# A change to a kernel

A Trainium2 kernel in raw Bass. Each change is traced through the code before it is run; then its result is given, and at the end why.

## The inputs

From the reference program:

~~~python
D_MODEL = 2048
BATCH = 1
SEQ = 256
DEPTH = 1
BRANCH_WIDTH = 1024
N_BRANCHES = 3
BLOCK_Q = 128
NORM_EPS = 1e-6
DA_HEADS = 8
DA_HEAD_DIM = 64
DA_V_DIM = 2 * DA_HEAD_DIM
ML_HEADS = 4
ML_QK_DIM = 128
ML_V_DIM = 256
ML_CONV = 4
ML_CHUNK = 64
ML_QK_WIDTH = 2 * ML_HEADS * ML_QK_DIM
DSA_HEADS = 8
DSA_LATENT = 256
DSA_V_DIM = 128
IDX_HEADS = 16
IDX_DIM = 64
IDX_TOPK_MAX = 256
IN_SPLITS = (
    DA_HEADS * 2 * DA_HEAD_DIM,
    DA_HEADS * 2 * DA_HEAD_DIM,
    DA_HEADS * DA_V_DIM,
    BRANCH_WIDTH,
    ML_QK_WIDTH,
    ML_HEADS * ML_V_DIM,
    2 * ML_HEADS,
    BRANCH_WIDTH,
    BRANCH_WIDTH,
    DSA_HEADS * DSA_LATENT,
    DSA_LATENT,
    IDX_HEADS * IDX_DIM,
    IDX_DIM,
    IDX_HEADS,
    BRANCH_WIDTH,
    N_BRANCHES * D_MODEL,
)
N_IN = sum(IN_SPLITS)
kernel_name = "hybrid_diffattn_mlstm_dsa_gated"
_drawn_inputs = setup_inputs
def setup_inputs(seed: int = 0) -> dict:
    key = jax.random.key(seed)
    ks = jax.random.split(key, 16)
    nrm = jax.random.normal
    f32 = jnp.float32
    x = nrm(ks[0], (BATCH, SEQ, D_MODEL), f32)
    pre_norm_g = 1.0 + 0.02 * nrm(ks[1], (DEPTH, D_MODEL), f32)
    w_in = nrm(ks[2], (DEPTH, D_MODEL, N_IN), f32) * (D_MODEL ** -0.5)
    da_lambda = 0.1 * nrm(ks[3], (DEPTH, 4, DA_HEAD_DIM), f32)
    da_norm_g = 1.0 + 0.02 * nrm(ks[4], (DEPTH, DA_V_DIM), f32)
    ml_conv_w = nrm(ks[5], (DEPTH, ML_CONV, ML_QK_WIDTH), f32) * (ML_CONV ** -0.5)
    ml_conv_b = 0.02 * nrm(ks[6], (DEPTH, ML_QK_WIDTH), f32)
    base = jnp.stack([jnp.zeros((ML_HEADS,), f32), jnp.linspace(3.0, 6.0, ML_HEADS, dtype=f32)])
    ml_gate_b = base[None] + 0.1 * nrm(ks[7], (DEPTH, 2, ML_HEADS), f32)
    ml_norm_g = 1.0 + 0.02 * nrm(ks[8], (DEPTH, ML_V_DIM), f32)
    dsa_kv_norm_g = 1.0 + 0.02 * nrm(ks[9], (DEPTH, DSA_LATENT), f32)
    dsa_ik_norm_g = 1.0 + 0.02 * nrm(ks[10], (DEPTH, IDX_DIM), f32)
    dsa_w_uv = nrm(ks[11], (DEPTH, DSA_HEADS, DSA_LATENT, DSA_V_DIM), f32) * (DSA_LATENT ** -0.5)
    w_branch = nrm(ks[12], (DEPTH, N_BRANCHES, BRANCH_WIDTH, D_MODEL), f32) * (BRANCH_WIDTH ** -0.5)
    w_out = nrm(ks[13], (DEPTH, D_MODEL, D_MODEL), f32) * (D_MODEL ** -0.5)
    post_norm_g = 1.0 + 0.02 * nrm(ks[14], (DEPTH, D_MODEL), f32)
    return {"x": x, "pre_norm_g": pre_norm_g, "w_in": w_in, "da_lambda": da_lambda,
            "da_norm_g": da_norm_g, "ml_conv_w": ml_conv_w, "ml_conv_b": ml_conv_b,
            "ml_gate_b": ml_gate_b, "ml_norm_g": ml_norm_g, "dsa_kv_norm_g": dsa_kv_norm_g,
            "dsa_ik_norm_g": dsa_ik_norm_g, "dsa_w_uv": dsa_w_uv, "w_branch": w_branch,
            "w_out": w_out, "post_norm_g": post_norm_g}
def setup_inputs(seed=0):
    import zlib
    import numpy as np
    out = dict(_drawn_inputs(seed))
    spreads = {}
    factors = {'da_lambda': 8.0,
     'da_norm_g': 4.81,
     'ml_conv_b': 8.0,
     'ml_norm_g': 7.666,
     'dsa_kv_norm_g': 8.0,
     'dsa_ik_norm_g': 3.815,
     'post_norm_g': 3.942}
    for name, (base, spread) in spreads.items():
        noise = np.random.default_rng([zlib.crc32(name.encode()), seed]).standard_normal(out[name].shape)
        drawn = base * np.exp(spread * noise) if base else spread * noise
        out[name] = __import__('jax').numpy.asarray(drawn.astype(out[name].dtype))
    for name, factor in factors.items():
        out[name] = (out[name] * factor).astype(out[name].dtype)
    return out
~~~

## The kernel

This version passes the check below. Parts that the changes do not touch are left out, as marked.

~~~python
import math
from contextlib import ExitStack
import concourse.bass as bass
from concourse import mybir
F32 = mybir.dt.float32
F32R = mybir.dt.float32r
ALU = mybir.AluOpType
ACT = mybir.ActivationFunctionType
AX = mybir.AxisListType
P = 128
D_MODEL = 2048
SEQ = 256
TILES = SEQ // P
# ... lines 14 to 16 left out
BRANCHES = 3
# ... lines 18 to 37 left out
GROUP = 512
UNIT_KT = 2
RING = 4
AHEAD = 4
FULL_UNITS = KT // UNIT_KT
# ... lines 43 to 53 left out
class Part:
    def __init__(self, unit0, group0, turns, units, groups):
        self.unit0, self.group0, self.turns, self.units, self.groups = unit0, group0, turns, units, groups
    def unit(self, i, k):
        return i * self.units + (self.unit0 + k)
    def group(self, i, k):
        return i * self.groups + (self.group0 + k)
    def next(self, turns, units, groups):
        return Part(self.unit0 + self.turns * self.units, self.group0 + self.turns * self.groups,
                    turns, units, groups)
PA0 = Part(0, 0, 1, 2 * FULL_UNITS, 2)
PS = PA0.next(1, FULL_UNITS, 1)
# ... lines 66 to 68 left out
PC = PB.next(4, 2 * FULL_UNITS, 2)
PAIR_UNITS = FULL_UNITS + HALF_UNITS
PP = [PC.next(4, PAIR_UNITS, 2)]
PV = PP[0].next(1, 2, 2)
PP.append(PV.next(4, PAIR_UNITS, 2))
PP.append(PP[1].next(4, PAIR_UNITS, 2))
# ... lines 75 to 80 stand in the diff
    use = (part.unit0 + k) // RING
    small0, small1 = PS.unit0 // RING, PA1.unit0 // RING
    small_uses = min(max(use + 1 - small0, 0), small1 - small0)
    return i * (16 * part.units // RING) + (16 * (use + 1) + 32 * small_uses)
def unit_width(part, k):
    return SMALL if PS.unit0 <= part.unit0 + k < PA1.unit0 else GROUP
class Steps:
    def __init__(self, engine, sem):
        self.engine, self.sem, self.base, self.k, self.per, self.i = engine, sem, 0, 0, 0, 0
# ... lines 90 to 98 left out
def build(nc, x, pre_norm_g, w_in, da_lambda, da_norm_g, ml_conv_w, ml_conv_b, ml_gate_b, ml_norm_g,
          dsa_kv_norm_g, dsa_ik_norm_g, dsa_w_uv, w_branch, w_out, post_norm_g, out):
    with ExitStack() as ctx:
        def sb(name, shape, dt=F32):
            return ctx.enter_context(nc.sbuf_tensor(name, shape, dt))
        def sem(name):
            return ctx.enter_context(nc.semaphore(name))
        xboth = sb("xboth", [P, KT, 2, SEQ], F32R)
        xhi, xlo = xboth[:, :, 0, :], xboth[:, :, 1, :]
        raw = sb("raw", [P, RING, UNIT_KT, GROUP])
        whi = sb("whi", [P, RING, UNIT_KT, GROUP], F32R)
        wlo = sb("wlo", [P, RING, UNIT_KT, GROUP], F32R)
        area0 = sb("area0", [P, TILES, 4096])
# ... lines 112 to 118 left out
        mixed = sb("mixed", [P, TILES, D_MODEL])
        scratch = sb("scratch", [P, 3330])
        small = sb("small", [P, TILES, SMALL])
        ident = sb("ident", [P, P])
# ... lines 123 to 144 left out
        sso, rstdo = tiny[:, 68:76].rearrange("p (t g) -> p t g", t=TILES), tiny[:, 76:78]
# ... lines 146 to 157 left out
        def view(base, at, *shape):
            n = 1
            for s in shape:
                n *= s
            flat = base[:, at:at + n]
            if len(shape) == 2:
                return flat.rearrange("p (a b) -> p a b", a=shape[0])
            if len(shape) == 3:
                return flat.rearrange("p (a b c) -> p a b c", a=shape[0], b=shape[1])
            return flat
# ... lines 168 to 199 left out
        ik_sq = view(area1[:, 1, :], 512, TILES, IDX_DIM)
        ik2 = view(area1[:, 0, :], 512, TILES, 2 * IDX_DIM)
        rows_g = ya_blk[0:KT, 0, 0:P]
        dsa_v = view(area1[:, 0, :], 0, TILES, WIDTH)
        sig = view(area1[:, 1, :], 0, TILES, GROUP)
        prod = view(area1[:, 1, :], 1024, TILES, GROUP)
        room0, room1 = area1[:, 0, 2048:3072], area1[:, 1, 2048:3072]
        iqT = [area0[:, g, 2048:2048 + 4 * SEQ].rearrange("p (j s) -> p j s", j=4) for g in range(2)]
        idx_acc = view(scratch, 2048, 3 * P)
        select = view(scratch, 768, 3 * P)
        idx_relu = view(room1, 0, 2, 3 * P)
        dsa_qT = view(scratch, 2432, 2, SEQ)
        dsa_pT = view(room1, 512, 3 * P)
        dsa_s = view(scratch, 1152, 3 * P)
        dsa_sig = view(scratch, 1536, TILES, P)
# ... lines 215 to 221 stand in the diff
        stream = [[ctx.enter_context(nc.psum_tensor(f"stream{g}{t}", [P, GROUP], F32)) for t in range(TILES)]
                  for g in range(2)]
        M = [ctx.enter_context(nc.psum_tensor(f"mixer{n}", [P, GROUP], F32)) for n in range(4)]
        x_banks = [M[1], M[2], stream[1][0], stream[1][1], M[0], M[1], M[2], M[3]]
        def x_bank(k):
            return {1: M[3], 3: M[0]}.get(k, x_banks[k // 2])
        def out_pair(g):
            return (PP[2].group0 + g) % 2
        iq_group0 = PC.group0 + 2 * IQ_TURN
        iq_banks = [stream[(iq_group0 + j // 2) % 2][j % 2] for j in range(4)]
# ... lines 232 to 236 left out
        raw_landed = [sem(f"raw_landed{n}") for n in range(RING)]
        uv_landed = sem("uv_landed")
        end_landed = sem("end_landed")
        stored = sem("stored")
        whi_ready = sem("whi_ready")
        wlo_ready, pool_split = sem("wlo_ready"), sem("pool_split")
        units_done = sem("units_done")
# ... lines 244 to 272 left out
        gate_tanh, prod_ready, mixed_added, iw_fetched = (sem("gate_tanh"), sem("prod_ready"), sem("mixed_added"),
                                                          sem("iw_fetched"))
        iq_block, iq_taken = sem("iq_block"), sem("iq_taken")
        idx_scores, idx_relu_ready, idx_added = sem("idx_scores"), sem("idx_relu_ready"), sem("idx_added")
        dsa_turned = sem("dsa_turned")
        dsa_qhi_ready, dsa_qlo_ready = sem("dsa_qhi_ready"), sem("dsa_qlo_ready")
        dsa_logits, dsa_negmax, dsa_exp = sem("dsa_logits"), sem("dsa_negmax"), sem("dsa_exp")
# ... lines 280 to 290 stand in the diff
        w_in_d = w_in[0].rearrange("(k p) n -> p k n", p=P)
        w_branch_d = [w_branch[0, b].rearrange("(k p) n -> p k n", p=P) for b in range(BRANCHES)]
        w_out_d = w_out[0].rearrange("(k p) n -> p k n", p=P)
        block = ctx.enter_context(nc.Block())
        @block.sync
        def _(sp):
            def load_group(units, part, i, k0, source, col, ahead=False, waited=False):
                for u in range(units):
                    k = k0 + u
                    slot = (part.unit0 + k) % RING
                    if not (waited and u == 0):
                        sp.wait_ge(wlo_ready, part.unit(i, k) - RING + 1 + (ahead and u == units - 1))
                    sp.dma_start(raw[:, slot, :, :],
                                 source[:, UNIT_KT * u:UNIT_KT * (u + 1), bass.ds(col, GROUP)]
                                 ).then_inc(raw_landed[slot], 16)
            def load_small(u):
                slot = (PS.unit0 + u) % RING
                sp.wait_ge(wlo_ready, PS.unit(0, u) - RING + 1)
                for at, col, n in ((KV0, COL_DSA_KV, DSA_LATENT), (IK0, COL_IK, IDX_DIM + IDX_HEADS),
                                   (IF0, COL_ML_IF, 2 * ML_HEADS)):
                    sp.dma_start(raw[:, slot, :, at:at + n],
                                 w_in_d[:, UNIT_KT * u:UNIT_KT * (u + 1), col:col + n]
                                 ).then_inc(raw_landed[slot], 16)
            def load_x(n):
                part_of_x = slice(X_PIECES[n][0] * X_COLS, X_PIECES[n][1] * X_COLS)
                sp.dma_start(x_sb[:, :, part_of_x], x_d[:, :, part_of_x]).then_inc(x_landed[n], 16)
            def load_first(u, halves=(slice(None),)):
                if u >= RING:
                    sp.wait_ge(wlo_ready, u - RING + 1)
                for j in halves:
                    sp.dma_start(raw[:, u % RING, j, :],
                                 w_in_d[:, UNIT_KT * u:UNIT_KT * (u + 1), COL_A:COL_A + GROUP][:, j, :]
                                 ).then_inc(half_landed[u] if j == 0 else raw_landed[u % RING], 16)
# ... lines 324 to 336 left out
            sp.dma_start(rows[0:32, :], ml_conv_w[0].rearrange("j (b d) -> (j b) d", d=P)).then_inc(rows_landed, 16)
            sp.dma_start(rows[32:40, :], ml_conv_b[0].rearrange("(b d) -> b d", d=P)).then_inc(rows_landed, 16)
            load_group(FULL_UNITS, PA0, 0, FULL_UNITS, w_in_d, COL_A + GROUP)
            for to, of in ((lam_in[:, :, :].rearrange("p a b -> p (a b)"), da_lambda[0].rearrange("a b -> (a b)")),
                           (da_g[:, :], da_norm_g[0]), (ml_g[:, :], ml_norm_g[0]), (kv_g[:, :], dsa_kv_norm_g[0]),
                           (ik_g[:, :], dsa_ik_norm_g[0]), (gate_b[:, :], ml_gate_b[0].rearrange("a b -> (a b)"))):
                sp.dma_start(to, of.partition_broadcast(P)).then_inc(consts_landed, 16)
# ... lines 344 to 350 left out
            for turn0, col in ((0, COL_ML_QKV), (2, COL_ML_OZ)):
                if turn0 == 2:
                    sp.wait_ge(rows_stored, 16)
# ... lines 354 to 366 left out
            for b in range(BRANCHES):
                if b == 1:
                    for g in range(2):
                        slot = (PV.unit0 + g) % RING
                        sp.wait_ge(wlo_ready, PV.unit0 + g - RING + 1)
                        for c in range(2):
                            if c == 1:
                                sp.wait_ge(uv_landed, 16 * (g + 1))
                            sp.dma_start(raw[:, slot, c, :].rearrange("p (h v) -> p h v", v=P),
                                         dsa_w_uv[0, 4 * g:4 * g + 4, c * P:(c + 1) * P].rearrange("h p v -> p h v")
                                         ).then_inc(raw_landed[slot] if c else uv_landed, 16)
                if b == BRANCHES - 1:
                    break
                with sp.Fori(0, PP[b].turns) as i:
                    load_group(FULL_UNITS, PP[b], i, 0, w_in_d, i * GROUP + (COL_GATES + b * D_MODEL), ahead=True)
                    load_group(HALF_UNITS, PP[b], i, FULL_UNITS, w_branch_d[b], i * GROUP, waited=True)
            for i in range(PP[2].turns):
                load_group(FULL_UNITS, PP[2], i, 0, w_in_d, i * GROUP + (COL_GATES + 2 * D_MODEL), ahead=True)
                if i == TILES:
                    sp.dma_start(post_g, post_norm_g[0].partition_broadcast(P)).then_inc(end_landed, 16)
                load_group(HALF_UNITS, PP[2], i, FULL_UNITS, w_branch_d[2], i * GROUP, waited=True)
# ... lines 388 to 399 stand in the diff
        def _(pool):
            steps = Steps(pool, pool_step)
            steps.step(nc.gpsimd.memset(ident[:, :], 0.0))
            nc.gpsimd.affine_select(out=ident[:, :], in_=ident[:, :], compare_op=ALU.not_equal, fill=1.0, base=0,
                                    pattern=[[-1, P]], channel_multiplier=1).then_inc(masks_ready, 1)
# ... lines 405 to 413 left out
            for to, at, n in ((kv_sq, KV0, DSA_LATENT), (ik_sq, IK0, IDX_DIM)):
# ... lines 415 to 420 left out
            with pool.Fori(0, PC.turns) as i:
                pool.wait_ge(units_done, PC.unit(i, 0))
# ... lines 423 to 429 left out
                nc.gpsimd.tensor_copy(guard_h, guard[:, :, bass.ds(i, 1)].rearrange("p t h -> p (t h)")
                                      ).then_inc(ml_fetched, 1)
                pool.wait_ge(ml_exp, i + 1)
                diagonals = ml_E.rearrange("p (c n) -> p c n", n=P)[:, 0:3:2, :]
# ... lines 434 to 439 stand in the diff
            fetch_iw(IW0)
            with pool.Fori(0, IDX_HEADS // 2 - 1) as p:
                pool.wait_ge(idx_added, p * 4 + 5)
                fetch_iw(p * 2 + (IW0 + 2))
            for part, i, k in POOLED:
                n = k + AHEAD
                slot = (part.unit0 + n) % RING
# ... lines 447 to 452 stand in the diff
                n = k + AHEAD
                slot = (part.unit0 + n) % RING
                width = unit_width(part, n)
                act.wait_ge(raw_landed[slot], landed_count(part, i, n))
                if part.unit0 + n >= RING:
                    act.wait_ge(units_done, part.unit(i, n) - RING + 1)
                nc.scalar.activation(whi[:, slot, :, 0:width], raw[:, slot, :, 0:width], ACT.Copy
                                     ).then_inc(whi_ready, 1)
            def take_group(part, i, k_end, bank_pair, to, width=GROUP):
                act.wait_ge(units_done, part.unit(i, k_end))
                for t in range(TILES):
                    nc.scalar.activation(to[t], stream[bank_pair][t][:, 0:width], ACT.Copy, scale=rstdx[:, t:t + 1]
# ... lines 465 to 467 left out
            nc.scalar.activation(cols[:, 40:56], M[0][:, 0:KT], ACT.Copy).then_inc(cols_ready, 1)
            act.wait_ge(cols_ready, 1)
            def x_high(k):
                nc.scalar.activation(xhi[:, k, :], x_bank(k)[:, (k % 2) * SEQ:(k % 2 + 1) * SEQ], ACT.Copy,
                                     scale=cols[:, 40 + k:41 + k]).then_inc(xhi_ready, 1)
            def round_half(u, j):
                act.wait_ge(raw_landed[u] if j else half_landed[u], 16)
# ... lines 475 to 481 left out
            for j in range(UNIT_KT):
                act.wait_ge(x_turned, UNIT_KT + j + 1)
# ... lines 484 to 535 left out
            nc.scalar.activation(cols[:, 0:40], M[3][:, 0:40], ACT.Copy).then_inc(cols_ready, 1)
            act.wait_ge(row_ready, 2)
            nc.scalar.activation(row_c, row_c, ACT.Exp, scale=-1.0).then_inc(row_act, 1)
# ... lines 539 to 546 left out
            for i in range(PB.turns):
                for s in range(2):
                    h = i * 2 + s
                    for u in range(FULL_UNITS):
# ... lines 551 to 553 left out
                        if u == 1:
                            nc.scalar.activation(da_sig, area0[:, :, bass.ds(h * P + 3 * WIDTH, P)], ACT.Tanh,
                                                 scale=0.5).then_inc(da_tz, 1)
# ... lines 557 to 564 left out
                        if u == 6:
                            act.wait_ge(da_aT_psum, h + 1)
                            nc.scalar.activation(da_aT, M[3][:, 0:3 * P], ACT.Copy).then_inc(da_aT_ready, 1)
# ... lines 568 to 570 left out
            def round_ya(b):
                act.wait_ge(ya_turned, b + 1)
                nc.scalar.activation(yhi[:, 2 * b:2 * b + 2, :], ya_T[b % 2], ACT.Copy).then_inc(yhi_ready, 1)
            def mlstm_turn(i, take):
                for v in range(2 * FULL_UNITS):
# ... lines 576 to 581 left out
                    if v == 4:
                        act.wait_ge(ml_conv, i + 1)
                        nc.scalar.activation(ml_sT, ml_cT, ACT.Tanh, scale=0.5).then_inc(ml_ts, 1)
                        act.wait_ge(ml_arg, i * 2 + 2)
                        nc.scalar.activation(ml_E, ml_E, ACT.Exp).then_inc(ml_exp, 1)
                    if v == 11:
                        act.wait_ge(ml_gated, i + 1)
                        nc.scalar.activation(ml_to, area1[:, :, bass.ds(i * ML_V + 2 * WIDTH, ML_V)], ACT.Tanh,
                                             scale=0.5).then_inc(ml_toz, 1)
                        nc.scalar.activation(ml_tz, area1[:, :, bass.ds(i * ML_V + 3 * WIDTH, ML_V)], ACT.Tanh,
                                             scale=0.5).then_inc(ml_toz, 1)
# ... lines 593 to 598 left out
                    if v == 13:
                        if i > 0:
                            act.wait_ge(ml_squared, i * TILES)
                        for t in range(TILES):
                            act.wait_ge(ml_h_ready, i * 2 + t + 3)
                            nc.scalar.activation(ml_sq[:, t, :], area1[:, t, WIDTH + i * ML_V:WIDTH + (i + 1) * ML_V],
                                                 ACT.Square, accum_out=ml_ss[:, i, t:t + 1]).then_inc(ml_squared, 1)
# ... lines 606 to 618 left out
            def gates(part, i, n0):
                act.wait_ge(units_done, part.unit(i, FULL_UNITS))
                act.wait_ge(prod_ready, i * 2 + (2 * n0 + 2))
                for t in range(TILES):
                    nc.scalar.activation(sig[:, t, :], stream[part.group0 % 2][t][:, :], ACT.Tanh,
                                         scale=half_rstdx[:, t:t + 1]).then_inc(gate_tanh, 1)
# ... lines 625 to 641 left out
            nc.scalar.activation(chi[:, :, :], cT, ACT.Copy).then_inc(chi_ready, 1)
# ... lines 643 to 647 left out
            def round_y(b, turned):
                nc.scalar.activation(yhi[:, 2 * b:2 * b + 2, :], turned, ACT.Copy).then_inc(yhi_ready, 1)
# ... lines 650 to 652 left out
            for g in range(2):
                round_unit(PV, 0, g)
                act.wait_ge(units_done, PV.unit0 + g + 1)
                for t in range(TILES):
                    nc.scalar.activation(dsa_v[:, t, g * GROUP:(g + 1) * GROUP], stream[(PV.group0 + g) % 2][t][:, :],
                                         ACT.Copy).then_inc(v_taken, 1)
            act.wait_ge(dsa_turned, 1)
            nc.scalar.activation(dsa_qhi[:, :, :], dsa_qT[:, :, P:], ACT.Copy).then_inc(dsa_qhi_ready, 1)
            for i in range(PP[1].turns):
                for v in range(PAIR_UNITS):
# ... lines 663 to 665 left out
                    if u == 5 and h < DSA_HEADS - 1:
                        act.wait_ge(dsa_logits, h + 1)
                        act.wait_ge(dsa_turned, h + 2)
                        nc.scalar.activation(dsa_qhi[:, :, :], dsa_qT[:, :, P:], ACT.Copy).then_inc(dsa_qhi_ready, 1)
                    if u == 2:
# ... lines 671 to 676 left out
                        nc.scalar.activation(dsa_sig, area0[:, :, bass.ds(h * P + 3 * WIDTH, P)], ACT.Tanh,
                                             scale=0.5).then_inc(dsa_tz, 1)
                    if u == 3:
                        act.wait_ge(dsa_pT_psum, h + 1)
                        nc.scalar.activation(dsa_pT, M[2][:, 0:3 * P], ACT.Copy).then_inc(dsa_pT_ready, 1)
# ... lines 682 to 693 stand in the diff
                    round_unit(PP[2], i, v)
                    if i == 0 and v in (0, 4):
                        for b in range(v // 2, v // 2 + 2):
                            act.wait_ge(y_turned, 4 + b + 1)
                            round_y(b, yc_T[b // 2][:, 2 * (b % 2):2 * (b % 2) + 2, :])
                    if v == FULL_UNITS - 1:
                        gates(PP[2], i, 8)
            for v in range(PAIR_UNITS):
                round_unit(PP[2], PP[2].turns - 1, v)
                if v == FULL_UNITS - 1:
                    gates(PP[2], PP[2].turns - 1, 8)
                if v >= FULL_UNITS - 1:
                    act.wait_ge(units_done, PP[2].unit(PP[2].turns - 1, FULL_UNITS))
                    for b in MERGED_AT[v]:
# ... lines 708 to 732 stand in the diff
            def turn_block(to, of, n):
                p, c = n // 4, n % 4
                return nc.vector.transpose(to[c * 32:(c + 1) * 32, :, :, p * 32:(p + 1) * 32],
                                           of[p * 32:(p + 1) * 32, :, :, c * 32:(c + 1) * 32])
            def split_unit(part, i, k):
                n = k + AHEAD
                slot = (part.unit0 + n) % RING
                width = unit_width(part, n)
                dve.wait_ge(whi_ready, part.unit(i, n) + 1)
                nc.vector.tensor_tensor(wlo[:, slot, :, 0:width], raw[:, slot, :, 0:width],
                                        whi[:, slot, :, 0:width].bitcast(F32), ALU.subtract).then_inc(wlo_ready, 1)
            def split_after_pool(part, i, k):
                n = k + AHEAD
                slot = (part.unit0 + n) % RING
                dve.wait_ge(whi_ready, part.unit(i, n) + 1)
                dve.wait_ge(pool_split, AFTER_POOLED.index((part, i, k)) + 1)
                nc.vector.tensor_tensor(wlo[:, slot, :, :], raw[:, slot, :, :], whi[:, slot, :, :].bitcast(F32),
                                        ALU.subtract).then_inc(wlo_ready, 2)
# ... lines 751 to 757 left out
            nc.vector.memset(spare[7], 0.0).then_inc(gate_tanh, 2)
            nc.vector.memset(spare[8], 0.0).then_inc(prod_ready, 2)
# ... lines 760 to 766 left out
            def split_half(u, j):
                dve.wait_ge(whi_ready if j else half_whi, u + 1)
                nc.vector.tensor_tensor(wlo[:, u, j, :], raw[:, u, j, :], whi[:, u, j, :].bitcast(F32),
                                        ALU.subtract).then_inc(wlo_ready if j else half_wlo, 1)
# ... lines 771 to 788 left out
            nc.vector.tensor_scalar(rstdx, ssx, 1.0 / D_MODEL, EPS, ALU.mult, ALU.add).then_inc(msx_ready, 1)
# ... lines 790 to 853 left out
            def turn_prep(n):
# ... lines 855 to 857 left out
                to, of = slice(c * 32, (c + 1) * 32), slice(p * 32, (p + 1) * 32)
# ... lines 859 to 882 left out
            nc.vector.tensor_tensor(row_c, row_c, row_b, ALU.add).then_inc(row_ready, 1)
# ... lines 884 to 894 left out
            for i in range(PB.turns):
                steps.enter(0, 2 * 7)
                for s in range(2):
                    h = i * 2 + s
                    for u in range(FULL_UNITS):
# ... lines 900 to 910 left out
                        if u == 3 and h == DA_HEADS - 1:
                            dve.wait_ge(rows_squared, 1)
                            for n, to in enumerate((acol, guard)):
                                nc.vector.tensor_copy(to, rows_T[:, n, :, 0:ML_HEADS]).then_inc(cols_spread, 1)
# ... lines 915 to 931 left out
                        if u == 4:
# ... lines 933 to 936 left out
                            for t, a, n in ((0, 0, P), (1, P, 2 * P)):
                                steps.step(nc.vector.tensor_scalar(da_a[:, a:a + n], da_s[:, 0, a:a + n],
                                                                   da_rsum_c[:, 2 * t:2 * t + 1], None, ALU.mult))
                                nc.vector.scalar_tensor_tensor(da_a[:, a:a + n], da_s[:, 1, a:a + n],
                                                               da_rsum_c[:, 2 * t + 1:2 * t + 2], da_a[:, a:a + n],
                                                               ALU.mult, ALU.add).then_inc(da_attn, 1)
# ... lines 943 to 949 left out
            nc.vector.tensor_scalar(da_ss, da_ss, 1.0 / DA_V, EPS, ALU.mult, ALU.add).then_inc(da_ms, 1)
# ... lines 951 to 976 left out
            def take_iq(g):
                for j in range(4):
                    if j < 3:
                        dve.wait_ge(iq_block, 3 * g + j + 1)
                    else:
                        dve.wait_ge(units_done, PC.unit(IQ_TURN, (g + 1) * FULL_UNITS))
                    nc.vector.tensor_reduce(iqT[g][:, j, TOPK:], iq_banks[j][:, 0:2 * LATE].rearrange("p (a s) -> p s a", a=2),
                                            AX.X, ALU.add).then_inc(iq_taken, 1)
                nc.vector.memset(spare[0], 0.0).then_inc(banks_free, TILES)
            def mlstm_turn(i, take):
                for v in range(2 * FULL_UNITS):
# ... lines 988 to 1016 left out
                    if v == 3:
                        nc.vector.tensor_scalar(ml_E[:, 0:SEQ], ml_negM[:, bass.ds(i, 1), :].rearrange("p h s -> p (h s)"),
                                                acol_h[:, 0:1], 0.0, ALU.add, ALU.min).then_inc(ml_arg, 1)
                        nc.vector.tensor_scalar(ml_E[:, SEQ:], ml_negM[:, bass.ds(i, 1), P:].rearrange("p h s -> p (h s)"),
                                                acol_h[:, 1:2], 0.0, ALU.add, ALU.min).then_inc(ml_arg, 1)
# ... lines 1022 to 1056 left out
            nc.vector.tensor_scalar(ml_ss, ml_ss, 1.0 / ML_V, EPS, ALU.mult, ALU.add).then_inc(ml_ms, 1)
# ... lines 1058 to 1065 left out
            def gate_branch(part, i, n0):
                dve.wait_ge(units_done, part.unit(i, PAIR_UNITS))
                dve.wait_ge(gate_tanh, i * 2 + (2 * n0 + 4))
                for t in range(TILES):
                    columns = mixed[:, t, bass.ds(i * GROUP, GROUP)]
                    nc.vector.scalar_tensor_tensor(prod[:, t, :] if n0 else columns, sig[:, t, :], 1.0,
                                                   stream[(part.group0 + 1) % 2][t][:, :], ALU.add, ALU.mult
                                                   ).then_inc(prod_ready, 1)
                if n0:
                    for t in range(TILES):
                        dve.wait_ge(prod_ready, i * 2 + (2 * n0 + t + 3))
                        columns = mixed[:, t, bass.ds(i * GROUP, GROUP)]
                        nc.vector.tensor_tensor(columns, columns, prod[:, t, :], ALU.add).then_inc(mixed_added, 1)
# ... lines 1079 to 1088 left out
            for i in range(IDX_TURNS):
                for v in range(PAIR_UNITS):
# ... lines 1091 to 1104 left out
                    if u == 2:
                        dve.wait_ge(idx_relu_ready, p * 2 + 2)
                        dve.wait_ge(iw_fetched, p + 1)
                        for e in range(2):
                            dve.wait_ge(idx_added, p * 4 + (2 * e + 1))
                            for t, a, n in ((0, 0, P), (1, P, 2 * P)):
                                nc.vector.scalar_tensor_tensor(idx_acc[:, a:a + n], idx_relu[:, e, a:a + n],
                                                               iw_pair[:, t, e:e + 1], idx_acc[:, a:a + n],
                                                               ALU.mult, ALU.add).then_inc(idx_added, 1)
# ... lines 1114 to 1154 left out
            dve.wait_ge(prod_ready, 2 + 2 * PP[0].turns)
# ... lines 1156 to 1220 left out
            def turn_mixed(c, n):
                if n == 0:
                    dve.wait_ge(mixed_added, 2 * (PP[1].turns + c + 1))
                last = turn_block(merged_T[c].rearrange("p k (t s) -> p k t s", t=TILES),
                                  mixed[:, :, c * GROUP:(c + 1) * GROUP].rearrange("p t (k d) -> p k t d", d=P), n)
                if n == 15:
                    last.then_inc(merged_turned, 1)
            dve.wait_ge(mixed_added, 2 * PP[1].turns)
            for i in range(PP[2].turns - 1):
                for v in range(PAIR_UNITS):
                    if (PP[2], i, v) in AFTER_POOLED:
                        split_after_pool(PP[2], i, v)
                    elif (PP[2], i, v) not in POOLED:
                        split_unit(PP[2], i, v)
# ... lines 1235 to 1238 left out
                        for b in range(2 * v - 10, 2 * v - 8):
                            split_y(b, yc_T[b // 2][:, 2 * (b % 2):2 * (b % 2) + 2, :], 8 + b + 1)
                    if i > 0 and v < 8:
                        for n in range(2):
                            turn_mixed(i - 1, 2 * v + n)
# ... lines 1244 to 1251 stand in the diff
                split_unit(PP[2], PP[2].turns - 1, v)
                if v < 8:
                    for n in range(2):
                        turn_mixed(2, 2 * v + n)
                if v >= FULL_UNITS - 1:
                    for b in MERGED_AT[v]:
                        merged_low(b)
            gate_branch(PP[2], PP[2].turns - 1, 8)
            def take_out(g, t):
                columns = slice(g * GROUP, (g + 1) * GROUP)
                dve.wait_ge(out_ss, TILES * g + t + 1)
# ... lines 1263 to 1276 stand in the diff
            steps.step(nc.vector.tensor_reduce(rstdo, sso[:, :, 0:ROW_OUT - 1], AX.X, ALU.add))
            for t in range(TILES):
                nc.vector.tensor_scalar(rstdo[:, t:t + 1], rstdo[:, t:t + 1], 1.0 / D_MODEL, EPS, ALU.mult, ALU.add
                                        ).then_inc(out_ms, 1)
            for t in range(TILES):
                take_out(ROW_OUT - 1, t)
                dve.wait_ge(out_std, t + 1)
# ... lines 1284 to 1290 stand in the diff
                                                   ALU.mult, ALU.add).then_inc(y_dve, 1)
        @block.tensor
        def _(pe):
            def multiply(part, i, k, u, units, bank_pair, left_hi, left_lo, width=GROUP, tiles=range(TILES)):
                slot = (part.unit0 + k) % RING
                pe.wait_ge(wlo_ready, part.unit(i, k) + 1)
                for j in range(UNIT_KT):
                    kt = UNIT_KT * u + j
                    first, final = kt == 0, kt == UNIT_KT * units - 1
                    for t in tiles:
                        to = stream[bank_pair][t][:, 0:width]
                        tokens = slice(t * P, (t + 1) * P)
                        high, low = whi[:, slot, j, 0:width], wlo[:, slot, j, 0:width]
                        nc.tensor.matmul(to, left_hi[:, kt, tokens], high, start=first, stop=False)
                        nc.tensor.matmul(to, left_hi[:, kt, tokens], low, start=False, stop=False)
                        last = nc.tensor.matmul(to, left_lo[:, kt, tokens], high, start=False, stop=final)
                if tiles[-1] == TILES - 1:
                    last.then_inc(units_done, 1)
                elif final:
                    last.then_inc(out_first_done, 1)
            def multiply_early(u, j):
                kt = UNIT_KT * u + j
# ... lines 1313 to 1318 left out
                pe.wait_ge(xhi_ready, kt + 1)
# ... lines 1320 to 1326 left out
                else:
                    pe.wait_ge(xlo_ready, kt + 1)
                    times(xlo, high)
                    pe.wait_ge(wlo_ready if j else half_wlo, u + 1)
                    last = times(xhi, low)
                if j == UNIT_KT - 1:
                    last.then_inc(units_done, 1)
# ... lines 1334 to 1341 left out
            nc.tensor.transpose(M[0][:, 0:KT], rows_g[:, :], ident[0:KT, 0:KT]).then_inc(cols_turned, 1)
            keep_busy(2)
            def turn_x(b):
# ... lines 1345 to 1349 left out
                for j in range(2):
                    if b == 1 and j == 1:
                        pe.wait_ge(cols_ready, 1)
                    for t in range(TILES):
                        kt = 2 * b + j
# ... lines 1355 to 1367 left out
            for u in range(EARLY, FULL_UNITS):
                pe.wait_ge(xlo_ready, UNIT_KT * u + 2)
# ... lines 1370 to 1388 left out
            nc.tensor.transpose(M[3][:, 0:40], rows[:, :], ident[0:40, 0:40]).then_inc(conv_turned, 1)
# ... lines 1390 to 1421 left out
            def project_iq(v, blocks):
                g, u = v // FULL_UNITS, v % FULL_UNITS
                slot = (PC.unit0 + v) % RING
                pe.wait_ge(wlo_ready, PC.unit(IQ_TURN, v) + 1)
                for j in blocks:
# ... lines 1427 to 1433 left out
                    for c in range(UNIT_KT):
                        kt = UNIT_KT * u + c
# ... lines 1436 to 1444 left out
                if 3 in blocks:
                    last.then_inc(units_done, 1)
# ... lines 1447 to 1482 left out
            def gate_units(part, i, v, n0):
                if v == 0:
                    pe.wait_ge(gate_tanh, i * 2 + (2 * n0 + 2))
                multiply(part, i, v, v, FULL_UNITS, part.group0 % 2, xhi, xlo)
            def branch_units(part, i, v, n0, ylo_count):
                if v == FULL_UNITS:
                    pe.wait_ge(prod_ready, i * 2 + (2 * n0 + 2))
# ... lines 1490 to 1520 left out
            pe.wait_ge(gate_tanh, 2 + 2 * PP[0].turns)
            multiply(PV, 0, 0, 0, 1, PV.group0 % 2, chi, clo)
            pe.wait_ge(prod_ready, 2 + 2 * PP[0].turns)
            multiply(PV, 0, 1, 0, 1, (PV.group0 + 1) % 2, chi, clo)
            pe.wait_ge(v_taken, 2)
            with pe.Fori(0, PP[1].turns) as i:
                for v in range(PAIR_UNITS):
# ... lines 1528 to 1533 left out
                    if u == 1:
# ... lines 1535 to 1540 left out
                        for c in range(2):
                            to = M[1][:, P:3 * P]
# ... lines 1543 to 1546 left out
                    if u == 3:
                        pe.wait_ge(dsa_exp, h * 2 + 2)
                        for b in range(3):
                            last = nc.tensor.transpose(M[2][:, b * P:(b + 1) * P], dsa_s[:, b * P:(b + 1) * P],
                                                       ident[:, :])
                        last.then_inc(dsa_pT_psum, 1)
                    if u == 4:
                        pe.wait_ge(v_taken, 4)
                        pe.wait_ge(dsa_pT_ready, h + 1)
                        pe.wait_ge(dsa_y, h * 2 + 1)
                        of_head = bass.ds(h * P, P)
                        nc.tensor.matmul(M[3][:, 0:P], dsa_pT[:, 0:P], dsa_v[:, 0, of_head], start=True, stop=True)
                        for t in range(TILES):
# ... lines 1560 to 1572 stand in the diff
                        gate_units(PP[2], i, v, 8)
                    else:
                        branch_units(PP[2], i, v, 8, 13)
            with pe.Fori(0, PP[2].turns - 1) as i:
                pair_turn(i)
            for v in range(PAIR_UNITS):
                if v < FULL_UNITS:
# ... lines 1580 to 1602 stand in the diff
                             tiles=(t,))
_INS = ["x", "pre_norm_g", "w_in", "da_lambda", "da_norm_g", "ml_conv_w", "ml_conv_b", "ml_gate_b", "ml_norm_g",
        "dsa_kv_norm_g", "dsa_ik_norm_g", "dsa_w_uv", "w_branch", "w_out", "post_norm_g"]
def kernel(**inputs):
    import numpy as np
# ... lines 1608 to 1615 left out
    out = nc.dram_tensor("out_0", (1, SEQ, D_MODEL), F32, kind="ExternalOutput").ap()
# ... lines 1617 to 1619 left out
~~~

## The check

Each version is built for the chip and then run in the instruction-level simulator with its race detector on. The run must end, and the outputs must be finite and agree with the reference within bounds. A version can fail by a data race, a semaphore race, a deadlock, NaN or inf, wrong values, a read of memory that it has not written, or a refusal by the build. The simulator fills memory that was never written with NaN and refuses most reads of bytes that still belong to an earlier tile.

## Change 1, to the kernel above

~~~diff
--- before.py
+++ after.py
@@ -75,6 +75,9 @@
 PO = PP[2].next(1, 4 * FULL_UNITS, 4)
 ALL_UNITS = PO.unit0 + PO.units
 LAST_KEPT = RING
+OUT_UNITS = ([(g, u) for g in range(2) for u in range(6)] + [(g, u) for g in range(2) for u in range(6, FULL_UNITS)]
+             + [(g, u) for g in range(2, 4) for u in range(FULL_UNITS)])
+OUT_TURNED = {k: range(2 * k, 2 * k + 2) for k in range(8)}
 POOLED = [(PP[1], PP[1].turns - 1, v) for v in (7, 9, 11)] + [(PP[2], 0, v) for v in (1, 3, 5)]
 AFTER_POOLED = [(PP[1], PP[1].turns - 1, v) for v in (8, 10)] + [(PP[2], 0, v) for v in (0, 2, 4, 6)]
 def landed_count(part, i, k):
@@ -215,7 +218,7 @@
         yb_T = [view(room0, 0, 4, SEQ), view(scratch, 768, 4, SEQ)]
         yc_T = [view(area0[:, c, :], 2048, 4, SEQ) for c in range(2)]
         MERGED_AT = {7: (0,), 8: (1,), 9: (2, 3), 10: (4,), 11: (5,)}
-        merged_T = [view(area0[:, c // 2, :], 1024 * (c % 2), 4, SEQ) for c in range(3)]
+        merged_T = [view(area0[:, c // 2, :], 1024 * (c % 2), 4, SEQ) for c in range(4)]
         out_sb = area0[:, :, 0:D_MODEL]
         x_again = area0[:, :, D_MODEL:2 * D_MODEL]
         post_g = area1[:, 0, D_MODEL:2 * D_MODEL]
@@ -280,11 +283,12 @@
         dsa_pT_psum, dsa_pT_ready = sem("dsa_pT_psum"), sem("dsa_pT_ready")
         chi_ready, clo_ready, v_taken = sem("chi_ready"), sem("clo_ready"), sem("v_taken")
         dsa_out, dsa_y, dsa_tz = sem("dsa_out"), sem("dsa_y"), sem("dsa_tz")
-        merged_turned, merged_psum = sem("merged_turned"), sem("merged_psum")
+        merged_turned = sem("merged_turned")
         merged_hi, merged_lo = sem("merged_hi"), sem("merged_lo")
         out_taken, out_ss, out_ms, out_std = sem("out_taken"), sem("out_ss"), sem("out_ms"), sem("out_std")
         rstdo_ready = sem("rstdo_ready")
         out_first_done, y_dve = sem("out_first_done"), sem("y_dve")
+        y_scaled, y_pool = sem("y_scaled"), sem("y_pool")
         ROW_OUT = D_MODEL // GROUP
         x_d = x[0].rearrange("(t p) d -> p t d", p=P)
         out_d = out[0].rearrange("(t p) d -> p t d", p=P)
@@ -388,12 +392,16 @@
                 if i < TILES:
                     sp.wait_ge(ylo_ready, 13)
                     sp.dma_start(x_again[:, i, :], x_d[:, i, :]).then_inc(end_landed, 16)
-            for g in range(ROW_OUT):
-                load_group(FULL_UNITS, PO, 0, g * FULL_UNITS, w_out_d, g * GROUP)
+            for k, (g, u) in enumerate(OUT_UNITS):
+                slot = (PO.unit0 + k) % RING
+                sp.wait_ge(wlo_ready, PO.unit(0, k) - RING + 1)
+                sp.dma_start(raw[:, slot, :, :],
+                             w_out_d[:, UNIT_KT * u:UNIT_KT * (u + 1), g * GROUP:(g + 1) * GROUP]
+                             ).then_inc(raw_landed[slot], 16)
             for t in range(TILES):
-                for g in range(ROW_OUT):
+                for g in range(t, ROW_OUT):
                     columns = slice(g * GROUP, (g + 1) * GROUP)
-                    sp.wait_ge(y_dve, t * ROW_OUT + g + 1)
+                    sp.wait_ge(y_dve, t * (ROW_OUT - 1) + g + 1)
                     sp.dma_start(out_d[:, t, columns], out_sb[:, t, columns]).then_inc(stored, 16)
             sp.wait_ge(stored, 16 * TILES * ROW_OUT)
         @block.gpsimd
@@ -434,6 +442,11 @@
                 nc.gpsimd.tensor_tensor(diagonals, diagonals, upper[:, :].unsqueeze(1).broadcast_to([P, 2, P]),
                                         ALU.mult).then_inc(ml_E_ready, 1)
                 pool.wait_ge(ml_h_ready, i * 2 + 4)
+            def finish_block():
+                to = out_sb[:, 1, 0:GROUP]
+                pool.wait_ge(end_landed, 48)
+                pool.wait_ge(y_scaled, 1)
+                nc.gpsimd.tensor_tensor(to, to, x_again[:, 1, 0:GROUP], ALU.add).then_inc(y_pool, 1)
             def fetch_iw(at):
                 nc.gpsimd.tensor_copy(iw_pair, small[:, :, bass.ds(at, 2)]).then_inc(iw_fetched, 1)
             pool.wait_ge(banks_free, 4 + 2 * (PC.group0 + 6))
@@ -447,6 +460,7 @@
                 pool.wait_ge(whi_ready, part.unit(i, n) + 1)
                 nc.gpsimd.tensor_tensor(wlo[:, slot, :, :], raw[:, slot, :, :], whi[:, slot, :, :].bitcast(F32),
                                         ALU.subtract).then_inc(pool_split, 1)
+            finish_block()
         @block.scalar
         def _(act):
             def round_unit(part, i, k):
@@ -682,12 +696,8 @@
                     if v == FULL_UNITS - 1:
                         gates(PP[1], i, 4)
             def merged_high(b):
-                if b < 6:
-                    act.wait_ge(merged_turned, b // 2 + 1)
-                    turned = merged_T[b // 2][:, 2 * (b % 2):2 * (b % 2) + 2, :]
-                else:
-                    act.wait_ge(merged_psum, b - 5)
-                    turned = M[b % 4][:, :].rearrange("p (k s) -> p k s", k=2)
+                act.wait_ge(merged_turned, b // 2 + 1)
+                turned = merged_T[b // 2][:, 2 * (b % 2):2 * (b % 2) + 2, :]
                 nc.scalar.activation(xhi[:, 2 * b:2 * b + 2, :], turned, ACT.Copy).then_inc(merged_hi, 1)
             for i in range(PP[2].turns - 1):
                 for v in range(PAIR_UNITS):
@@ -708,25 +718,30 @@
                         merged_high(b)
             act.wait_ge(lam_sum_ready, 2)
             nc.scalar.activation(sqrt_first, one, ACT.Sqrt)
-            for g in range(ROW_OUT):
-                for u in range(FULL_UNITS):
-                    if g == 0 and u == 2:
-                        for b in range(6, 8):
-                            merged_high(b)
-                    if PO.unit0 + g * FULL_UNITS + u + AHEAD < ALL_UNITS:
-                        round_unit(PO, 0, g * FULL_UNITS + u)
-                for t in range(TILES):
+            for k, (g, u) in enumerate(OUT_UNITS):
+                if PO.unit0 + k + AHEAD < ALL_UNITS:
+                    round_unit(PO, 0, k)
+                if k == 8:
+                    for b in range(6, 8):
+                        merged_high(b)
+                for t in range(TILES) if u == FULL_UNITS - 1 else ():
                     if g == ROW_OUT - 1 and t == 0:
                         act.wait_ge(out_first_done, 1)
                     else:
-                        act.wait_ge(units_done, PO.unit0 + (g + 1) * FULL_UNITS)
-                    nc.scalar.activation(mixed[:, t, 0:GROUP], stream[out_pair(g)][t][:, :], ACT.Square,
+                        act.wait_ge(units_done, PO.unit(0, k) + 1)
+                    nc.scalar.activation(mixed[:, t, (g % 2) * GROUP:(g % 2 + 1) * GROUP], stream[out_pair(g)][t][:, :], ACT.Square,
                                          accum_out=sso[:, t, g:g + 1]).then_inc(out_ss, 1)
                     if g == ROW_OUT - 1:
                         act.wait_ge(out_ms, t + 1)
                         act.wait_ge(out_ss, TILES * g + t + 1)
                         nc.scalar.activation(rstdo[:, t:t + 1], sso[:, t, g:g + 1], ACT.Sqrt, scale=1.0 / D_MODEL,
                                              bias=rstdo[:, t:t + 1]).then_inc(out_std, 1)
+            act.wait_ge(out_taken, TILES)
+            act.wait_ge(rstdo_ready, TILES)
+            nc.scalar.activation(out_sb[:, 1, 0:GROUP], out_sb[:, 1, 0:GROUP], ACT.Copy, scale=rstdo[:, 1:2]
+                                 ).then_inc(y_scaled, 1)
+            act.wait_ge(y_pool, 1)
+            nc.scalar.dma_start(out_d[:, 1, 0:GROUP], out_sb[:, 1, 0:GROUP]).then_inc(stored, 16)
         @block.vector
         def _(dve):
             steps = Steps(dve, dve_step)
@@ -1244,8 +1259,7 @@
                 gate_branch(PP[2], i, 8)
             def merged_low(b):
                 dve.wait_ge(merged_hi, b + 1)
-                turned = (merged_T[b // 2][:, 2 * (b % 2):2 * (b % 2) + 2, :] if b < 6
-                          else M[b % 4][:, :].rearrange("p (k s) -> p k s", k=2))
+                turned = merged_T[b // 2][:, 2 * (b % 2):2 * (b % 2) + 2, :]
                 nc.vector.tensor_tensor(xlo[:, 2 * b:2 * b + 2, :], turned,
                                         xhi[:, 2 * b:2 * b + 2, :].bitcast(F32), ALU.subtract).then_inc(merged_lo, 1)
             for v in range(PAIR_UNITS):
@@ -1263,14 +1277,15 @@
                 nc.vector.tensor_tensor(out_sb[:, t, columns], stream[out_pair(g)][t][:, :], post_g[:, columns],
                                         ALU.mult).then_inc(out_taken, 1)
             dve.wait_ge(end_landed, 48)
-            for g in range(ROW_OUT):
-                for u in range(FULL_UNITS):
-                    if g == 0 and u == 2:
-                        for b in range(6, 8):
-                            merged_low(b)
-                    if PO.unit0 + g * FULL_UNITS + u + AHEAD < ALL_UNITS:
-                        split_unit(PO, 0, g * FULL_UNITS + u)
-                if g < ROW_OUT - 1:
+            for k, (g, u) in enumerate(OUT_UNITS):
+                if PO.unit0 + k + AHEAD < ALL_UNITS:
+                    split_unit(PO, 0, k)
+                for n in OUT_TURNED.get(k, ()):
+                    turn_mixed(3, n)
+                if k == 9:
+                    for b in range(6, 8):
+                        merged_low(b)
+                if u == FULL_UNITS - 1 and g < ROW_OUT - 1:
                     for t in range(TILES):
                         take_out(g, t)
             dve.wait_ge(out_ss, TILES * (ROW_OUT - 1))
@@ -1284,7 +1299,7 @@
                 nc.vector.reciprocal(rstdo[:, t:t + 1], rstdo[:, t:t + 1]).then_inc(rstdo_ready, 1)
                 dve.wait_ge(rstdo_ready, t + 1)
                 dve.wait_ge(out_taken, TILES * (ROW_OUT - 1) + t + 1)
-                for g in range(ROW_OUT):
+                for g in range(t, ROW_OUT):
                     to = out_sb[:, t, g * GROUP:(g + 1) * GROUP]
                     nc.vector.scalar_tensor_tensor(to, to, rstdo[:, t:t + 1],
                                                    x_again[:, t, g * GROUP:(g + 1) * GROUP],
@@ -1560,13 +1575,6 @@
                             last = nc.tensor.matmul(M[3][:, P:2 * P], dsa_pT[:, (1 + t) * P:(2 + t) * P],
                                                     dsa_v[:, t, of_head], start=(t == 0), stop=(t == 1))
                         last.then_inc(dsa_out, 1)
-            def turn_merged(b):
-                for j in range(2):
-                    for t in range(TILES):
-                        kt = 2 * b + j
-                        last = nc.tensor.transpose(M[b % 4][:, j * SEQ + t * P:j * SEQ + (t + 1) * P],
-                                                   mixed[:, t, kt * P:(kt + 1) * P], ident[:, :])
-                last.then_inc(merged_psum, 1)
             def pair_turn(i):
                 for v in range(PAIR_UNITS):
                     if v < FULL_UNITS:
@@ -1580,23 +1588,19 @@
                     gate_units(PP[2], PP[2].turns - 1, v, 8)
                 else:
                     branch_units(PP[2], PP[2].turns - 1, v, 8, 13)
-            for g in range(ROW_OUT):
+            for k, (g, u) in enumerate(OUT_UNITS):
+                if u == 0:
+                    if g == 0:
+                        pe.wait_ge(gate_tanh, 2 + 2 * 4 * BRANCHES)
+                    elif g == 1:
+                        pe.wait_ge(prod_ready, 2 + 2 * 4 * BRANCHES)
+                    else:
+                        pe.wait_ge(out_taken, TILES * (g - 1))
+                        pe.wait_ge(out_ss, TILES * (g - 1))
                 if g == 0:
-                    pe.wait_ge(gate_tanh, 2 + 2 * 4 * BRANCHES)
-                elif g == 1:
-                    pe.wait_ge(prod_ready, 2 + 2 * 4 * BRANCHES)
-                else:
-                    pe.wait_ge(out_taken, TILES * (g - 1))
-                    pe.wait_ge(out_ss, TILES * (g - 1))
-                for u in range(FULL_UNITS):
-                    if g == 0:
-                        pe.wait_ge(merged_lo, u + 1)
-                    if g < ROW_OUT - 1 or u < FULL_UNITS - LAST_KEPT:
-                        multiply(PO, 0, g * FULL_UNITS + u, u, FULL_UNITS, out_pair(g), xhi, xlo)
-                    if g == 0 and u == 1:
-                        pe.wait_ge(mixed_added, 2 * 4 * (BRANCHES - 1))
-                        for b in range(6, 8):
-                            turn_merged(b)
+                    pe.wait_ge(merged_lo, u + 1)
+                if g < ROW_OUT - 1 or u < FULL_UNITS - LAST_KEPT:
+                    multiply(PO, 0, k, u, FULL_UNITS, out_pair(g), xhi, xlo)
             for t in range(TILES):
                 for u in range(FULL_UNITS - LAST_KEPT, FULL_UNITS):
                     multiply(PO, 0, (ROW_OUT - 1) * FULL_UNITS + u, u, FULL_UNITS, out_pair(ROW_OUT - 1), xhi, xlo,
~~~

### Trace

1. The diff, in order.
 - Adds `OUT_UNITS` (32 pairs) and `OUT_TURNED` (k 0..7, blocks 2k and 2k+1).
 - `merged_T` gains c=3: `area0[:, 1, 1024:2048]`.
 - Drops `merged_psum`; adds `y_scaled`, `y_pool`.
 - SP loads w_out in `OUT_UNITS` order; it stores 7 blocks and no longer block (t=1, g=0).
 - Pool gains `finish_block`, an add into `out_sb[:, 1, 0:512]`.
 - ACT: `merged_high` always reads `merged_T`; the output loop is reordered; Square scratch alternates `mixed` columns 0:512 and 512:1024; a tail scales the block and stores it by DMA.
 - DVE: `merged_low` always reads `merged_T`; `turn_mixed(3, n)` is added; the final t=1 loop starts at g=1.
 - PE: `turn_merged` on M banks goes, with its `mixed_added` wait; the loop is reordered.

2. Index check. KT is 16, so `FULL_UNITS` is 8. k 0..5 are (0,0..5), k 6..11 are (1,0..5), k 12,13 are (0,6..7), k 14,15 are (1,6..7), k 16..23 are g=2 and k 24..31 are g=3. That makes 32 = `4 * FULL_UNITS`. The PE tail uses `(ROW_OUT - 1) * FULL_UNITS + u` = 24+u, which matches g=3. SP, ACT, DVE and PE all index slot by k and SP picks the column by (g, u), so each slot holds the data PE expects.

3. Does `turn_mixed(3, ...)` read finished data? n=0 waits `mixed_added >= 2 * (4 + 3 + 1)` = 16. Two increments per turn come from four turns of PP[1] and four of PP[2], total 16, all from DVE instructions placed earlier. It cannot block. k=0..7 give n=0..15, and n=15 raises `merged_turned` to 4.

4. Who else touches `area0[:, 1, 1024:2048]`? `x_again` and `yc_T` begin at column 2048; `merged_T[2]` ends at 1024. Earlier uses of these columns stand in lines left out. By then `gate_branch` of the last turn has waited for `units_done` of unit (3, 12) and for `gate_tanh`, so the PE work and the gate activations of every prior turn are behind DVE. The sibling `merged_T[1]` covers the same columns of row 0 in the turn before the last. Nothing printed reads them later under an old name.

5. Is `merged_T[3]` overwritten too early? `take_out(2, 1)` writes `area0[:, 1, 1024:1536]` at k=23 and `take_out(3, 1)` the rest at the end. ACT reads at k=8 and raises `merged_hi` to 7 and 8. DVE waits on those in `merged_low` at k=9, and its own reads there raise `merged_lo`, for which PE waits before the `units_done` that ACT's Square waits for; `take_out` waits for the `out_ss` of that Square, so the writes follow the reads. `take_out(0, t)` and `take_out(1, t)` at k=13 and 15 cover `merged_T[0]` and part of `merged_T[2]`, whose readers passed the same counts. Ordered.

6. Deadlock question around k=8. ACT k=8 rounds n=12 and needs `units_done >= PO.unit0 + 9`, that is PE k=8 done. PE k=8 needs `wlo` of n=8, made at DVE k=4, and g=1 u=2, whose operands have `merged_lo >= 6` since k=5. ACT then waits `merged_turned >= 4`, from DVE k=7, which needs only whi n=11 from ACT k=7. DVE k=9 splits n=13, which ACT k=9 makes after PE k=9, then takes `merged_hi` 7 and 8. PE k=12 waits `merged_lo >= 7` and wlo n=12 from DVE k=8. The chain moves.

7. Later trips. PE k=13 finishes g=0; ACT k=13 waits `PO.unit(0, 13) + 1`, squares, `out_ss` 1,2; DVE `take_out(0, t)` waits t+1 and raises `out_taken` to 2. PE k=14,15 use wlo from DVE k=10,11, so do not depend on that. k=15 gives `out_ss` 4 and `out_taken` 4. PE k=16 waits 2 and 2; k=24 waits 4 and 4. At k=31 ACT waits `out_first_done` for t=0 and `PO.unit0 + 32` for t=1. ACT and DVE rounding stops after n=31, as `unit0 + k + AHEAD < ALL_UNITS` demands.

8. Can two open groups harm each other in PSUM? g=0 and g=1 use pairs `out_pair(0)` and `out_pair(1)`, four separate banks. The Trainium skill's PSUM page says a start clears bits only in its own bank, so g=1's start at k=6 leaves g=0's partial sums alone. k=0 waits `gate_tanh` 26 for the gate pair, k=6 waits `prod_ready` 26 for the branch pair, and both totals are 2+24. ACT reads a bank before DVE through `out_ss`, and PE returns after `out_taken`. No collision.

9. Is xhi/xlo chunk 12..15 overwritten while read? The last gate matmuls are behind the ACT wait on `PP[2].unit(3, FULL_UNITS)`, and g=0,1 reach u=6 only after `merged_lo` 7 and 8. g=1 u<6 reads chunks 0..11 only. The removed PE wait guarded only its own read of `mixed`, now gone.

10. Square scratch. The new columns 512:1024 were last read by `turn_mixed(1, ...)`. ACT has seen `merged_turned >= 4` at k=8, before the first Square at k=13, so every DVE read of `mixed` is done.

11. The moved block. `take_out` order makes `out_taken >= 2` mean (0,0) and (0,1), so `out_sb[:, 1, 0:512]` is written. `rstdo_ready >= 2` covers `rstdo[:, 1:2]`. ACT scales in place with a [P,1] scale and Copy, a form already in `take_group`. Pool waits `end_landed` 48 (three DMAs of 16) and `y_scaled`; both operands are SBUF, legal for Pool. ACT waits `y_pool`, then issues the DMA; the skill's DMA page names ACT as a hardware-descriptor issuer. DVE at t=1 starts at g=1, so no second writer.

12. Counts at the end. `y_dve` goes 1..4 for t=0, then 5..7. SP waits g+1, then 3+g+1 = 5,6,7. `stored` gets 7·16 from SP and 16 from ACT, 128, and SP waits 16·2·4 = 128, a value only all eight can reach. No wait is met by the wrong increment.

13. Weighing. The riskiest new access is the write of `merged_T[3]` over older columns and its later reuse by `out_sb`. `mixed_added >= 16` with `gate_branch`'s waits closes the front, and `merged_hi` for ACT's reads, with `merged_lo` through PE and ACT to `out_ss` for DVE's own reads, closes the back. Remaining doubt rests on left-out views. The forecast is that the version meets the check.

Verdict before the run: it passes the check (chance of passing: 88 in 100).

### Result

The version passed the check.

## Why change 1 passed

A near version deadlocked:

~~~text
DeadlockException: Deadlock detected!
simulate(): machine quiescent with 29 timeline(s) still parked — deadlock:
  core 0 I-1013: parked on SemWait { wait: SyncWait { sync_type: semaphore, id: 120, ant_name: Some("wlo_ready"), wait_mode: sem_ge_imm, wait_value: Some(298), wait_reg: None }, receive_overhead_ns: 0 }
  core 0 I-1279: parked on SemWait { wait: SyncWait { sync_type: semaphore, id: 117, ant_name: Some("end_landed"), wait_mode: sem_ge_imm, wait_value: Some(48), wait_reg: None }, receive_overhead_ns: 8 }
[cut]
~~~

From that version to this one:

~~~diff
--- before.py
+++ after.py
@@ -455,5 +455,4 @@
                 pool.wait_ge(idx_added, p * 4 + 5)
                 fetch_iw(p * 2 + (IW0 + 2))
-            finish_block()
             for part, i, k in POOLED:
                 n = k + AHEAD
@@ -462,4 +461,5 @@
                 nc.gpsimd.tensor_tensor(wlo[:, slot, :, :], raw[:, slot, :, :], whi[:, slot, :, :].bitcast(F32),
                                         ALU.subtract).then_inc(pool_split, 1)
+            finish_block()
         @block.scalar
         def _(act):
@@ -730,5 +730,5 @@
                     else:
                         act.wait_ge(units_done, PO.unit(0, k) + 1)
-                    nc.scalar.activation(mixed[:, t, 0:GROUP], stream[out_pair(g)][t][:, :], ACT.Square,
+                    nc.scalar.activation(mixed[:, t, (g % 2) * GROUP:(g % 2 + 1) * GROUP], stream[out_pair(g)][t][:, :], ACT.Square,
                                          accum_out=sso[:, t, g:g + 1]).then_inc(out_ss, 1)
                     if g == ROW_OUT - 1:
~~~

Most at risk is the new work on the Pool queue. `finish_block` waits for `end_landed` 48, and those 48 come from three SP loads placed in the turns of `PP[2]`: two of `x_again` and one of `post_g`. `y_scaled` comes later still.

SP gets through those turns only as `wlo_ready` rises. DVE leaves the `POOLED` units to Pool, and `split_after_pool` waits on `pool_split` before `.then_inc(wlo_ready, 2)`. Pool must therefore run the whole `POOLED` loop before it waits for `end_landed`. The line that keeps this right is `finish_block()` standing after `for part, i, k in POOLED:`.

The near version put the call before the loop. Pool stopped at `end_landed`, `pool_split` never rose, DVE stopped at its first `split_after_pool`, and SP could not issue the loads that raise `end_landed`. The message prints both ends: I-1279 parked on `end_landed` 48, likely the Pool wait though DVE has one with the same value, and I-1013 parked on `wlo_ready` 298, likely a load or multiply starved by that stop. The list is cut, and its printed lines name no engine.

The rule is in the code: a wait blocks everything behind it on the same queue. The changed `Square` destination adds no wait and has no part in the deadlock.

On a chip. No chip run of this version is shown, and a pass in the simulator leaves that open.

The trace in hindsight. The forecast was right, but the trace missed the riskiest place. Step 11 checked `finish_block`: "Pool waits `end_landed` 48 (three DMAs of 16) and `y_scaled`", and did not test it against the `POOLED` loop ahead of it, on which those loads depend. Step 6 followed ACT, DVE, PE and not Pool.

Step 5 is false in "part of `merged_T[2]`": for t=1, groups 0 and 1 cover columns 0:1024 of `area0[:, 1, :]`, all 4·256 = 1024 columns of it. The order holds, since `merged_low` for blocks 4 and 5 raises `merged_lo`, for which PE waits before the `units_done` that ACT's Square waits for, and `take_out` waits for the `out_ss` of that Square before those writes.

The other counts recompute: 16 for `mixed_added`, 26, 7 for `y_dve`, 128 for `stored`. Step 4 rested on left-out lines about older users of `area0`; the pass settles that doubt for the simulator only.

To carry over. When a wait for late data is added to an engine's queue, check that all work behind it on that queue is not itself needed, through other semaphores, to produce that data; here Pool's `POOLED` splits had to come before `finish_block()`.
